# Finer spreading of the turned FFN hidden-block stores to DRAM across the gate/up and down-projection phases

A Trainium2 kernel in Tile, reviewed for correctness before it was run.

## The reference

~~~python
import numpy as np
import jax
import jax.numpy as jnp
from jax import lax
D_MODEL = 2048
BATCH = 1
SEQ = 512
DEPTH = 1
MEM_LEN = 256
EPS = 1e-6
NEG = -1e30
BIG = 1e30
NSA_HEADS = 8
NSA_KV_HEADS = 2
NSA_GROUP = NSA_HEADS // NSA_KV_HEADS
NSA_DK = 128
NSA_DV = 128
CMP_LEN = 32
CMP_STRIDE = 16
CMP_HIDDEN = 256
SEL_BLOCK = 64
SEL_TOP = 16
WINDOW = 512
NSA_QBLOCK = 64
GLA_HEADS = 4
GLA_DK = 128
GLA_DV = 256
GLA_GATE_RANK = 16
GLA_GATE_NORM = 16.0
GLA_CHUNK = 64
D_MIX = NSA_HEADS * NSA_DV + GLA_HEADS * GLA_DV
MEM_HEADS = 4
MEM_DH = 128
D_FF = -(-8 * D_MODEL // (3 * 256)) * 256
IN_SIZES = (
    NSA_HEADS * NSA_DK,
    NSA_KV_HEADS * NSA_DK, NSA_KV_HEADS * NSA_DV,
    NSA_KV_HEADS * NSA_DK, NSA_KV_HEADS * NSA_DV,
    NSA_KV_HEADS * NSA_DK, NSA_KV_HEADS * NSA_DV,
    3 * NSA_HEADS,
    GLA_HEADS * GLA_DK, GLA_HEADS * GLA_DK,
    GLA_HEADS * GLA_DV,
    GLA_GATE_RANK,
    GLA_HEADS * GLA_DV,
)
D_IN = sum(IN_SIZES)
kernel_name = 'hymba_nsa_gla_alibi_memory_block'
def rms_norm(u, g):
    uf = u.astype(jnp.float32)
    y = uf * lax.rsqrt(jnp.mean(uf * uf, axis=-1, keepdims=True) + EPS)
    return (y * g.astype(jnp.float32)).astype(u.dtype)
def alibi_slopes(n):
    return jnp.exp2(-8.0 * jnp.arange(1, n + 1, dtype=jnp.float32) / n)
def split_points():
    return np.cumsum(np.array(IN_SIZES))[:-1].tolist()
def nsa_mixer(q, k_cmp, v_cmp, k_slc, v_slc, k_win, v_win, gates,
              g_q, g_kc, g_ks, g_kw, pe_k, pe_v, w_ck1, w_ck2, w_cv1, w_cv2):
    f32 = jnp.float32
    B, T = q.shape[0], q.shape[1]
    HKV, G, QB = NSA_KV_HEADS, NSA_GROUP, NSA_QBLOCK
    n_cmp = (T - CMP_LEN) // CMP_STRIDE + 1
    n_sel = T // SEL_BLOCK
    n_top = min(SEL_TOP, n_sel)
    n_qb = T // QB
    ratio = SEL_BLOCK // CMP_STRIDE
    lead = CMP_LEN // CMP_STRIDE - 1
    tok = jnp.arange(n_cmp)[:, None] * CMP_STRIDE + jnp.arange(CMP_LEN)[None, :]
    def compress(u, pe, w1, w2):
        blk = u[:, tok] + pe[None, None, :, None, :]
        blk = blk.transpose(0, 1, 3, 2, 4).reshape(B, n_cmp, HKV, -1)
        return (jax.nn.silu(blk @ w1) @ w2).transpose(0, 2, 1, 3)
    kc = rms_norm(compress(k_cmp, pe_k, w_ck1, w_ck2), g_kc)
    vc = compress(v_cmp, pe_v, w_cv1, w_cv2)
    cmp_end = jnp.arange(n_cmp) * CMP_STRIDE + (CMP_LEN - 1)
    cmp_mid = jnp.arange(n_cmp).astype(f32) * CMP_STRIDE + 0.5 * (CMP_LEN - 1)
    r = np.arange(ratio + lead)
    st = CMP_STRIDE * (r - lead)
    ov = jnp.asarray((np.minimum(st + CMP_LEN, SEL_BLOCK) - np.maximum(st, 0)) / CMP_STRIDE, f32)
    sel_idx = jnp.arange(n_sel)[:, None] * ratio + jnp.asarray(r)[None, :]
    ksb = rms_norm(k_slc, g_ks).reshape(B, n_sel, SEL_BLOCK, HKV, NSA_DK).transpose(0, 3, 1, 2, 4)
    vsb = v_slc.reshape(B, n_sel, SEL_BLOCK, HKV, NSA_DV).transpose(0, 3, 1, 2, 4)
    pad_t = ((0, 0), (0, 0), (WINDOW, 0), (0, 0))
    kwp = jnp.pad(rms_norm(k_win, g_kw).transpose(0, 2, 1, 3), pad_t)
    vwp = jnp.pad(v_win.transpose(0, 2, 1, 3), pad_t)
    slopes = alibi_slopes(NSA_HEADS).reshape(HKV, G)
    sl5 = slopes[None, :, :, None, None]
    sl6 = slopes[None, :, :, None, None, None]
    jb = jnp.arange(n_sel)
    bi = jnp.arange(B)[:, None, None, None]
    hi = jnp.arange(HKV)[None, :, None, None]
    qn = rms_norm(q, g_q) * (NSA_DK ** -0.5)
    qs = qn.reshape(B, n_qb, QB, HKV, G, NSA_DK).transpose(1, 0, 3, 4, 2, 5)
    gs = gates.reshape(B, n_qb, QB, HKV, G, 3).transpose(1, 0, 3, 4, 2, 5)
    def block(args):
        c, qb, gb = args
        t = c * QB + jnp.arange(QB)
        s = jnp.einsum('bkgtd,bknd->bkgtn', qb, kc).astype(f32)
        vis = t[:, None] >= cmp_end[None, :]
        s = jnp.where(vis, s - sl5 * (t[:, None].astype(f32) - cmp_mid[None, :]), NEG)
        p = jax.nn.softmax(s, axis=-1)
        p = jnp.where(jnp.any(vis, axis=-1)[:, None], p, 0.0)
        o_cmp = jnp.einsum('bkgtn,bknd->bkgtd', p.astype(vc.dtype), vc)
        imp = jnp.pad(p.sum(2), ((0, 0), (0, 0), (0, 0), (lead, lead)))
        imp = jnp.einsum('bktjr,r->bktj', imp[..., sel_idx], ov)
        cur = (t // SEL_BLOCK)[:, None]
        forced = (jb == 0) | (jb == cur) | (jb == cur - 1)
        score = jnp.where(forced, BIG, jnp.where(jb <= cur, imp, NEG))
        top_s, top_i = lax.top_k(score, n_top)
        ks_g = ksb[bi, hi, top_i]
        vs_g = vsb[bi, hi, top_i]
        pos = top_i[..., None] * SEL_BLOCK + jnp.arange(SEL_BLOCK)
        tt = t[:, None, None]
        ok = (top_s > 0.5 * NEG)[..., None] & (pos <= tt)
        s = jnp.einsum('bkgtd,bktnsd->bkgtns', qb, ks_g).astype(f32)
        s = jnp.where(ok[:, :, None], s - sl6 * (tt - pos).astype(f32)[:, :, None], NEG)
        p = jax.nn.softmax(s.reshape(s.shape[:4] + (-1,)), axis=-1).reshape(s.shape)
        o_slc = jnp.einsum('bkgtns,bktnsd->bkgtd', p.astype(vs_g.dtype), vs_g)
        kw = lax.dynamic_slice_in_dim(kwp, c * QB, QB + WINDOW, axis=2)
        vw = lax.dynamic_slice_in_dim(vwp, c * QB, QB + WINDOW, axis=2)
        pos_w = c * QB - WINDOW + jnp.arange(QB + WINDOW)
        dw = t[:, None] - pos_w[None, :]
        okw = (dw >= 0) & (dw < WINDOW) & (pos_w >= 0)[None, :]
        s = jnp.einsum('bkgtd,bksd->bkgts', qb, kw).astype(f32)
        s = jnp.where(okw, s - sl5 * dw.astype(f32), NEG)
        p = jax.nn.softmax(s, axis=-1)
        o_win = jnp.einsum('bkgts,bksd->bkgtd', p.astype(vw.dtype), vw)
        return gb[..., 0:1] * o_cmp + gb[..., 1:2] * o_slc + gb[..., 2:3] * o_win
    out = lax.map(block, (jnp.arange(n_qb), qs, gs))
    return out.transpose(1, 0, 4, 2, 3, 5).reshape(B, T, NSA_HEADS, NSA_DV)
def gla_mixer(q, k, v, log_a):
    B, T, H, DK = q.shape
    DV = v.shape[-1]
    C = GLA_CHUNK
    n = T // C
    def chunks(u):
        return u.astype(jnp.float32).reshape(B, n, C, H, -1).transpose(1, 0, 3, 2, 4)
    causal = jnp.tril(jnp.ones((C, C), bool))[:, :, None]
    def step(S, inp):
        qc, kc, vc, ac = inp
        b = jnp.cumsum(ac, axis=2)
        decay = jnp.exp(jnp.where(causal, b[:, :, :, None, :] - b[:, :, None, :, :], -jnp.inf))
        attn = jnp.einsum('bhid,bhjd,bhijd->bhij', qc, kc, decay)
        o = (jnp.einsum('bhij,bhjv->bhiv', attn, vc)
             + jnp.einsum('bhid,bhdv->bhiv', qc * jnp.exp(b), S))
        b_end = b[:, :, -1:, :]
        S = (S * jnp.exp(b_end[:, :, 0, :, None])
             + jnp.einsum('bhjd,bhjv->bhdv', kc * jnp.exp(b_end - b), vc))
        return S, o
    S0 = jnp.zeros((B, H, DK, DV), jnp.float32)
    _, o = lax.scan(step, S0, (chunks(q), chunks(k), chunks(v), chunks(log_a)))
    return o.transpose(1, 0, 3, 2, 4).reshape(B, T, H, DV)
def hybrid_layer(x, mem, g_mix, w_in, b_nsa_gate, g_q, g_kc, g_ks, g_kw, pe_k, pe_v,
                 w_ck1, w_ck2, w_cv1, w_cv2, g_nsa_out, w_gk2, b_gk, g_gla_out, w_out,
                 g_cross, g_mem, w_cq, w_ck, w_cv, g_cq, g_ck, w_co, g_ffn, w_gu, w_down):
    B, T, _ = x.shape
    M = mem.shape[1]
    h = rms_norm(x, g_mix)
    (q, k_c, v_c, k_s, v_s, k_w, v_w, g_logit,
     q_l, k_l, v_l, a_l, r_l) = jnp.split(h @ w_in, split_points(), axis=-1)
    def heads(u, nh):
        return u.reshape(B, T, nh, -1)
    hkv = NSA_KV_HEADS
    gates = jax.nn.sigmoid(g_logit + b_nsa_gate).reshape(B, T, NSA_HEADS, 3)
    o_nsa = nsa_mixer(heads(q, NSA_HEADS), heads(k_c, hkv), heads(v_c, hkv), heads(k_s, hkv),
                      heads(v_s, hkv), heads(k_w, hkv), heads(v_w, hkv), gates,
                      g_q, g_kc, g_ks, g_kw, pe_k, pe_v, w_ck1, w_ck2, w_cv1, w_cv2)
    o_nsa = rms_norm(o_nsa, g_nsa_out).reshape(B, T, -1)
    log_a = jax.nn.log_sigmoid((a_l @ w_gk2 + b_gk).astype(jnp.float32)) / GLA_GATE_NORM
    o_gla = gla_mixer(heads(q_l, GLA_HEADS) * (GLA_DK ** -0.5), heads(k_l, GLA_HEADS),
                      heads(v_l, GLA_HEADS), heads(log_a, GLA_HEADS))
    o_gla = rms_norm(o_gla, g_gla_out).astype(x.dtype).reshape(B, T, -1) * jax.nn.silu(r_l)
    x = x + jnp.concatenate([o_nsa, o_gla], axis=-1) @ w_out
    hq = rms_norm(x, g_cross)
    hm = rms_norm(mem, g_mem)
    cq = rms_norm((hq @ w_cq).reshape(B, T, MEM_HEADS, MEM_DH), g_cq) * (MEM_DH ** -0.5)
    ck = rms_norm((hm @ w_ck).reshape(B, M, MEM_HEADS, MEM_DH), g_ck)
    cv = (hm @ w_cv).reshape(B, M, MEM_HEADS, MEM_DH)
    s = jnp.einsum('bthd,bmhd->bhtm', cq, ck).astype(jnp.float32)
    p = jax.nn.softmax(s, axis=-1).astype(cv.dtype)
    x = x + jnp.einsum('bhtm,bmhd->bthd', p, cv).reshape(B, T, -1) @ w_co
    hf = rms_norm(x, g_ffn)
    gg, uu = jnp.split(hf @ w_gu, 2, axis=-1)
    return x + (jax.nn.silu(gg) * uu) @ w_down
def setup_inputs(seed: int = 0) -> dict:
    key = jax.random.key(seed)
    keys = iter(jax.random.split(key, 40))
    L = DEPTH
    def nrm(shape, scale):
        return scale * jax.random.normal(next(keys), shape, jnp.float32)
    def gain(n):
        return 1.0 + nrm((L, n), 0.05)
    return {
        'x': nrm((BATCH, SEQ, D_MODEL), 1.0),
        'mem': nrm((BATCH, MEM_LEN, D_MODEL), 1.0),
        'g_mix': gain(D_MODEL),
        'w_in': nrm((L, D_MODEL, D_IN), D_MODEL ** -0.5),
        'b_nsa_gate': nrm((L, 3 * NSA_HEADS), 0.1),
        'g_q': gain(NSA_DK),
        'g_kc': gain(NSA_DK),
        'g_ks': gain(NSA_DK),
        'g_kw': gain(NSA_DK),
        'pe_k': nrm((L, CMP_LEN, NSA_DK), 0.5),
        'pe_v': nrm((L, CMP_LEN, NSA_DV), 0.5),
        'w_ck1': nrm((L, CMP_LEN * NSA_DK, CMP_HIDDEN), (CMP_LEN * NSA_DK) ** -0.5),
        'w_ck2': nrm((L, CMP_HIDDEN, NSA_DK), CMP_HIDDEN ** -0.5),
        'w_cv1': nrm((L, CMP_LEN * NSA_DV, CMP_HIDDEN), (CMP_LEN * NSA_DV) ** -0.5),
        'w_cv2': nrm((L, CMP_HIDDEN, NSA_DV), CMP_HIDDEN ** -0.5),
        'g_nsa_out': gain(NSA_DV),
        'w_gk2': nrm((L, GLA_GATE_RANK, GLA_HEADS * GLA_DK), GLA_GATE_RANK ** -0.5),
        'b_gk': nrm((L, GLA_HEADS * GLA_DK), 0.1),
        'g_gla_out': gain(GLA_DV),
        'w_out': nrm((L, D_MIX, D_MODEL), D_MIX ** -0.5),
        'g_cross': gain(D_MODEL),
        'g_mem': gain(D_MODEL),
        'w_cq': nrm((L, D_MODEL, MEM_HEADS * MEM_DH), D_MODEL ** -0.5),
        'w_ck': nrm((L, D_MODEL, MEM_HEADS * MEM_DH), D_MODEL ** -0.5),
        'w_cv': nrm((L, D_MODEL, MEM_HEADS * MEM_DH), D_MODEL ** -0.5),
        'g_cq': gain(MEM_DH),
        'g_ck': gain(MEM_DH),
        'w_co': nrm((L, MEM_HEADS * MEM_DH, D_MODEL), (MEM_HEADS * MEM_DH) ** -0.5),
        'g_ffn': gain(D_MODEL),
        'w_gu': nrm((L, D_MODEL, 2 * D_FF), D_MODEL ** -0.5),
        'w_down': nrm((L, D_FF, D_MODEL), D_FF ** -0.5),
    }
def reference(x, mem, g_mix, w_in, b_nsa_gate, g_q, g_kc, g_ks, g_kw, pe_k, pe_v,
              w_ck1, w_ck2, w_cv1, w_cv2, g_nsa_out, w_gk2, b_gk, g_gla_out, w_out,
              g_cross, g_mem, w_cq, w_ck, w_cv, g_cq, g_ck, w_co, g_ffn, w_gu, w_down):
    for l in range(DEPTH):
        x = hybrid_layer(x, mem, g_mix[l], w_in[l], b_nsa_gate[l], g_q[l], g_kc[l], g_ks[l],
                         g_kw[l], pe_k[l], pe_v[l], w_ck1[l], w_ck2[l], w_cv1[l], w_cv2[l],
                         g_nsa_out[l], w_gk2[l], b_gk[l], g_gla_out[l], w_out[l],
                         g_cross[l], g_mem[l], w_cq[l], w_ck[l], w_cv[l], g_cq[l], g_ck[l],
                         w_co[l], g_ffn[l], w_gu[l], w_down[l])
    return x
_drawn_inputs = setup_inputs
def setup_inputs(seed=0):
    import zlib
    import numpy as np
    out = dict(_drawn_inputs(seed))
    spreads = {}
    factors = {'b_nsa_gate': 3.769,
     'g_q': 2.798,
     'g_kc': 7.227,
     'g_ks': 4.789,
     'g_kw': 4.935,
     'b_gk': 3.853,
     'g_gla_out': 3.239,
     'g_cross': 8.0,
     'g_mem': 8.0,
     'g_cq': 8.0,
     'g_ck': 8.0,
     'g_ffn': 8.0}
    for name, (base, spread) in spreads.items():
        noise = np.random.default_rng([zlib.crc32(name.encode()), seed]).standard_normal(out[name].shape)
        drawn = base * np.exp(spread * noise) if base else spread * noise
        out[name] = jnp.asarray(drawn.astype(out[name].dtype))
    for name, factor in factors.items():
        out[name] = (out[name] * factor).astype(out[name].dtype)
    return out
~~~

## The kernel before

This version passed the check below.

Parts that the change does not touch are left out, as marked.

~~~python
import math
from contextlib import ExitStack
import numpy as np
import concourse.bass as bass
import concourse.tile as tile
from concourse import mybir
from concourse._compat import with_exitstack
F32 = mybir.dt.float32
F32R = mybir.dt.float32r
U32 = mybir.dt.uint32
AF = mybir.ActivationFunctionType
OP = mybir.AluOpType
AX = mybir.AxisListType
T = 512
D = 2048
KT = D // 128
MEM = 256
NT = T // 128
D_FF = 5632
NF = D_FF // 128
KP = KT // 2
NB = D_FF // 512
AHEAD = 150
EVICT = 170
NK = NF // 2
NH = 8
GH = 4
GATE_NORM = 16.0
EPS = 1e-6
HEAD_SCALE = 128.0 ** -0.5
LEVELS = (64, 32, 16, 8, 4, 2, 1)
UM = {s: (n // 5, 256 * (n % 5)) for n, s in enumerate(LEVELS)}
UM[0] = 1, 512
POFF = (0, 128, 384, 768)
PTB = 1
MIX_ORDER = (0, 1, 4, 5, 2, 3, 8, 9, 10, 11, 12, 6, 13, 14, 15, 7)
IN_ORDER = (1, 2, 8, 3, 9, 4, 10, 5, 11, 6, 12, 7, 13)
TOFF = (0, 512, 896, 1152)
W_SUM, W_NORM, W_LEVEL = 3, 2, 2
FIRST_SUM, LAST_SUM = 70, 576
WARM = 18
X_AT = ("KV", (5, 6, 9, 8, 4, 11, 0, 3, 2, 7)), ("KS", (15, 12, 13, 14)), ("q1", (1,)), ("on", (10,))
OC = "M", "M", "on", "KV"
SV = {}
# ... lines 45 to 50 left out
NSV = _n
@with_exitstack
def hybrid_block(ctx: ExitStack, tc: tile.TileContext, x_t, mem_t, sv, cmat, umask, w_a, w_r67, w_v, w_vg, w_v3,
                 w_vsw, w_gk2, w_c1, w_c2, w_out, w_cq, w_ck, w_cv, w_co, w_gu, w_down, y_t):
    nc = tc.nc
    V, S, G, PE = nc.vector, nc.scalar, nc.gpsimd, nc.tensor
    const = ctx.enter_context(tc.tile_pool(name="const", bufs=1))
    held = ExitStack()
    pool_b = held.enter_context(tc.tile_pool(name="sbb", bufs=1))
    first = ExitStack()
    pool = first.enter_context(tc.tile_pool(name="sba", bufs=1, side="right"))
    LATE = {"X", "P", "PH", "PL", "Q", "n", "e", "st", "ss", "sm", "mn", "cf"}
    dram = ctx.enter_context(tc.tile_pool(name="dram", bufs=8, space=bass.MemoryType.DRAM))
    psp = ctx.enter_context(tc.tile_pool(name="ps", bufs=1, space=bass.MemoryType.PSUM))
    def sb(shape, tag, bufs, dt=F32):
        return (pool_b if tag in LATE else pool).tile(shape, dt, name=tag, tag=tag, bufs=bufs)
# ... lines 67 to 72 left out
    ones_r = pool.tile([128, 128], F32R, name="ones_r")
    for tag, bufs in (("KV", 12), ("on", 3), ("q1", 2), ("rs", 1)):
        sb([128, 512], tag, bufs)
    cm = pool.tile([128, 640], F32, name="cm")
    vc = pool.tile([96, 256], F32R, name="vc")
# ... lines 78 to 80 left out
    def bank(tag):
        return psp.tile([128, 512], F32, name=tag, tag=tag, bufs={"mm": 3, "s": 2, "t": 2, "o": 1}[tag])
    BUFS = {"X": 32, "KV": 12, "M": 4, "Q": 4, "st": 6, "e": 2, "q1": 2, "n": 3, "on": 3, "rs": 1, "ss": 1}
# ... lines 84 to 88 left out
    class Flows:
        def __init__(self):
            self.now, self.live, self.marks = 0, [], []
        def start(self, gen):
            f = [0, gen]
            self.live.append(f)
            self.step(f)
        def step(self, f):
# ... lines 97 to 100 left out
        def tick(self):
            self.now += 1
            while self.marks and self.marks[0][0] <= self.now:
                self.marks.pop(0)[1]()
            for f in list(self.live):
# ... lines 106 to 110 left out
        def drain(self):
            self.until(lambda: not self.live)
    flows = Flows()
    td = [dram.tile([128, 2048], F32, name="td", tag="td", bufs=NK) for kp in range(NK)]
    def add_quarters(j, accumulate):
        dst = [td[i % NK][:, 1024 * (i // NK):1024 * (i // NK) + 1024] for i in (j, j - NK)]
        def go():
# ... lines 118 to 121 left out
            tc.add_manual_dep(i.ins, last_mm[0].ins.name,
                              mybir.DependencyInfo(mybir.DependencyClass.Sync, mybir.DependencyReason.DATA),
                              reason="in its turn")
        return go
    gu0 = [dram.tile([128, 2048], F32, name="gu0", tag="gu0", bufs=KP) for kp in range(KP)]
    def add_block(kp, k):
        d = gu0[kp]
        def go():
# ... lines 130 to 135 left out
            tc.add_manual_dep(i.ins, last_mm[0].ins.name,
                              mybir.DependencyInfo(mybir.DependencyClass.Sync, mybir.DependencyReason.DATA),
                              reason="in its turn")
        return go
    turns = [((2 * j + k + 0.5) / (4 * NK), add_quarters(j, k)) for j in range(2 * NK) for k in range(2)]
    turns += [((4 * kp + k + 0.9) / (4 * KP), add_block(kp, k)) for kp in range(KP) for k in range(4)]
    turns.sort(key=lambda t: t[0])
    for n, (_, go) in enumerate(turns):
        flows.marks.append((FIRST_SUM + n * (LAST_SUM - FIRST_SUM) // len(turns), go))
    last_split = []
    def behind(*instructions):
# ... lines 147 to 156 left out
    def split_row(src, gain=None, tag="X"):
        pair = row(tag, F32R), row(tag, F32R)
        split(*pair, src, gain)
        return pair
    class Weights:
        def __init__(self, src, cols, cut=1024, ahead=400, raws=(), step=1024):
# ... lines 163 to 178 left out
        def load(self):
# ... lines 180 to 184 left out
            for c in self.pieces(p)[1]:
                split(hi[:, c], lo[:, c], raw[:, c])
            self.parts.append((hi, lo))
        def __call__(self, a, n):
            if a // self.cut == len(self.parts):
# ... lines 190 to 193 left out
    def mm3(ps, lhs, rhs, start, stop, again=False):
        mm(ps, lhs[0], rhs[0], start=start, stop=False, skip_group_check=again)
        mm(ps, lhs[0], rhs[1], start=False, stop=False, skip_group_check=again)
        mm(ps, lhs[1], rhs[0], start=False, stop=stop, skip_group_check=again)
    def part(pair, a, n):
        return pair[0][:, a:a + n], pair[1][:, a:a + n]
    def view(t, at, *dims):
        return bass.AP(tensor=t.tensor, offset=t.offset + at, ap=[list(t.ap[0])] + [list(d) for d in dims])
# ... lines 202 to 205 left out
    held_vecs = const.tile([128, 192], F32, name="vecs")
    vecs = held_vecs[:, :NSV]
    ident = const.tile([128, 128], F32, name="ident")
    gates = pool.tile([128, NT, 24], F32, name="gates")
    fold = pool.tile([128, 64], F32, name="fold")
# ... lines 211 to 217 left out
    ones = pool.tile([128, 64], F32, name="ones")
# ... lines 219 to 248 left out
    def token_norm_col(ss, n, tiles, more=None):
        ps = bank("s")
        for i in range(tiles):
            if more is None:
                mm(ps[:, i:i + 1], ss[:, 128 * i:128 * i + 128], one, start=True, stop=True)
            else:
                for k, t in enumerate((ss, more)):
                    mm(ps[:, i:i + 1], view(t, 256 * (i // 2) + i % 2, (2, 128)), one, start=k == 0, stop=k == 1)
        rc = const.tile([128, 8], F32, name="rc", tag="rc", bufs=4)[:, :tiles]
        inv_rms(rc, ps[:, :tiles], n, const.tile([128, 32], F32, name="rt", tag="rt", bufs=1)[:, :tiles])
# ... lines 259 to 284 left out
    def natural(src, lhs, cols, n, before=None, after=None, tags=("mm", "mm", "o", "mm"), each=1):
        banks_ = [bank(tags[i]) for i in range(n // each)]
        acc = [banks_[i // each][:, cols * (i % each):cols * (i % each) + 512 // each] for i in range(n)]
        for kq in range(4):
# ... lines 289 to 291 left out
            for k in range(4):
                kt = 4 * kq + k
                for i in range(n):
                    mm3(acc[i][:, :cols], lhs(kt, i), w(cols * k, cols), start=kt == 0 and i % each == 0,
                        stop=kt == KT - 1 and i % each == each - 1)
                    if i % 2:
                        flows.tick()
# ... lines 299 to 301 left out
    def natural_end(acc, a, b, r, dst):
        out = []
        for i, t in enumerate(acc):
            d = dst(i)
            out.append(d)
            if isinstance(d, tuple):
                split(*d, t[:, a:b], r[:, i:i + 1])
# ... lines 309 to 319 left out
    def load_mem(kt):
# ... lines 321 to 323 left out
        t = mem_rows[kt]
        pair = row("X", F32R), row("X", F32R)
        for k in range(2):
            p = part(pair, MEM * k, MEM)
            split(*p, t[:, MEM * k:MEM * k + MEM], vec("g_mem", kt + k))
            mg.append(p)
        squares.append(t)
    def add_squares(ss):
        while squares:
# ... lines 333 to 349 left out
    def keep(t, tag, bufs):
        d = dram.tile([128, 512], F32, name=tag, tag=tag, bufs=bufs)
        G.dma_start(d, t)
        return d
    def spill(t):
        d = dram.tile([128, 512], F32, name="spill")
# ... lines 356 to 362 left out
    def mem_values(acc):
        while "col" not in mem:
            yield 1
        for i, t in enumerate(natural_end(acc, 0, 512, mem["col"], lambda i: row("Q"))):
            memkv["v", i] = spill(t)
    def mem_keys(acc):
# ... lines 369 to 379 left out
        for i in range(2):
            V.tensor_scalar(sc[:, 4 * i:4 * i + 4], sc[:, 4 * i:4 * i + 4], r[:, i:i + 1], None, op0=OP.mult)
            t = row("Q")
            V.tensor_mul(t.rearrange("p (h d) -> p h d", d=128), acc[i].rearrange("p (h d) -> p h d", d=128),
                         sc[:, 4 * i:4 * i + 4, None].to_broadcast([128, 4, 128]))
            rows.append(t)
        yield 8
        for a in range(2):
# ... lines 388 to 398 left out
    for kq in range(4):
# ... lines 400 to 408 left out
        if kq:
            with tc.high_priority(offset=20):
                for n, w in enumerate((wv, wk, wv, wk)):
                    w.load()
                    if n == 1:
# ... lines 414 to 435 left out
    def load_x(kt):
        xr = row("st")
        with tc.high_priority(offset=100):
            nc.sync.dma_start(xr, x_t[:, kt, :])
        xg.append(split_row(xr, vec("g_mix", kt)))
        if kt == 0:
            S.activation(ss, xr, AF.Square)
# ... lines 443 to 459 left out
    acc_3 = natural(w_v3, x_lhs, 256, NT, tags=("t", "t"), each=2)
    flows.until(lambda: "col" in norm)
    rs, rc = norm["row"], norm["col"]
    rc2 = small("rc2", 1)[:, :NT]
# ... lines 464 to 490 left out
    def gate_logits(acc):
# ... lines 492 to 514 left out
        norm["ga"] = ga
    flows.until(lambda: turned[0])
    v23 = [value_row(i) for i in range(NT)]
    natural_end(acc_3, 0, 256, rc, lambda i: half(v23[i], 256))
    acc = natural(w_vg, x_lhs, 296, NT, tags=("s", "s", "o", "t"))
    natural_end(acc, 40, 296, rc, lambda i: half(v23[i], 0))
    flows.start(gate_logits(acc))
    flows.start(turn_values(v23, "t"))
    vl.append(v23)
    V.tensor_add(fold, ident[:, :64], ident[:, 64:])
    mix = [None] * KT
    glas = []
    def gla_head(h, qk):
# ... lines 528 to 633 left out
        for m in range(2):
            o = bank("t" if m else "o")
            col = 256 * (h % 2) + 128 * m
            for j in range(NT):
                v = vl[h // 2][j][:, col:col + 128]
                mm(o[:, 128 * j:128 * j + 128], v, at[:, 128 * j:128 * j + 128], start=j == 0, stop=j in (0, 3))
                if j < 3:
                    n = 128 * (3 - j)
                    mm(o[:, 128 * j + 128:512], v, at[:, off[j]:off[j] + n], start=j == 0, stop=False)
            os.append(o)
            yield 1
        sq, s1 = row("on"), row("on")
# ... lines 646 to 651 left out
        for m in range(2):
            t = row("st")
            for d, a in ((t[:, :256], 0), (view(t, 383, (128, 2), (-1, 128)), 256)):
                f = (lambda x: x) if a == 0 else (lambda x: x.rearrange("p (j i) -> p j i", i=128))
                V.scalar_tensor_tensor(d, f(os[m][:, a:a + 256]), vec("g_gla", m), f(r[:, a:a + 256]), op0=OP.mult,
                                       op1=OP.mult)
            mix[8 + 2 * h + m] = spill(t)
    for h in range(GH):
        qk = []
        flows.start(gla_head(h, qk))
        for j, scale in ((2 * h, HEAD_SCALE), (2 * h + 1, 1.0)):
            ps, t = in_tile(j), row("Q")
            V.scalar_tensor_tensor(t[:, :256], ps[:, :256], scale, rs[:, :256], op0=OP.mult, op1=OP.mult)
            V.scalar_tensor_tensor(view(t, 383, (128, 2), (-1, 128)), ps[:, 256:].rearrange("p (j i) -> p j i", i=128),
                                   scale, rs[:, 256:].rearrange("p (j i) -> p j i", i=128), op0=OP.mult, op1=OP.mult)
            qk.append(t)
    def compress_blocks(us, pe, lu):
        blk = row("e").rearrange("p (l n) -> p l n", n=64)
# ... lines 670 to 677 left out
        for a in range(0, 8, 4):
            t = row("Q", F32R)
            t4 = t.rearrange("p (l r n) -> p l r n", r=2, n=64)
            split(t4[:, :, 0], t4[:, :, 1], blk[:, a:a + 4])
            halves.append(t)
        return halves
    def compress_unit(acc, which, lu, halves):
        w = Weights(w_c1[which, lu], 2048)
        for l in range(8):
# ... lines 687 to 689 left out
            high = (acc[:64, :256], halves[l // 4][:, c:c + 64], lo)
            first, last = lu == 0 and l == 0, lu == 3 and l == 7
            for i, m in enumerate((both, high) if first else (high, both)):
                mm(*m, start=first and i == 0, stop=last and i == 1)
            if l % 4 == 3:
                flows.tick()
# ... lines 696 to 714 left out
    def short_rows(n):
        us = []
        for kv in range(2):
            ps = in_tile(n + kv)
            u = row("KV")
            V.tensor_mul(u, ps, rs)
            us.append(u)
        return us
    c2 = row("st").rearrange("p (a m d) -> p a m d", a=2, m=2)
# ... lines 724 to 758 left out
    for b in range(2):
        for kv in range(2):
            pair = compress_blocks(us, "pe_k", 2 * b + kv)
            ps = in_tile(12 + 2 * b + kv)
            keys[b][kv] = (row("KV", F32R), row("KV", F32R)) if b else (wide(F32R), wide(F32R))
            flows.start(finish(head_norm(ps, rs, vec(("g_ks", "g_kw")[b]), part(keys[b][kv], 0 if b else 32, T)),
                               ("k", b, kv)))
            compress_unit(acc, 0, 2 * b + kv, pair)
    flows.start(finish(compressed_keys(acc), "kc"))
    def nsa_head(h, ps):
# ... lines 769 to 786 left out
        yield W_NORM
        while not {"kc", ("k", 0, kv), ("k", 1, kv)} <= done or h and ("s", h - 1) not in done:
            yield 1
        sm = triple("sm")
# ... lines 791 to 814 left out
        for b in range(2):
            p = sb([128, 1280], "P", 2)
            ps_.append(p)
            for i in range(NT):
                n = 128 * (i + 1)
# ... lines 820 to 822 left out
                q = part(qn, 128 * i, 128)
                c = 32 if b == 0 and i < 3 else 0
                mm3(s[:, :c + n], q, part(keys[b][kv], 0 if b or c else 32, c + n), start=True, stop=True)
                if c and i == 0:
                    mm3(s[:, 160:192], part(qn, 384, 128), part(keys[0][kv], 0, 32), start=True, stop=True)
                    visible(3, s[:, 160:192])
# ... lines 829 to 839 left out
        done.add(("s", h))
        while "vc" not in done or h and ("a", h - 1) not in done:
            yield 1
        pct = bank("t")
# ... lines 844 to 849 left out
        for b in range(2):
# ... lines 851 to 858 left out
            def weigh(j):
                n = 128 * (NT - j)
                mm3(o[:, 128 * j:], part(vsw[j], 256 * b + 128 * kv, 128), part(pt, TOFF[j], n),
                    start=False, stop=b == 1 and j == NT - 1)
            turn(0)
            yield 2
# ... lines 865 to 885 left out
    pairs = []
    acc = natural(w_vsw, x_lhs, 512, NT, lambda kq: pairs.append(compress_blocks(us, "pe_v", kq)),
                  lambda kq: compress_unit(acc_c, 1, kq, pairs[kq]))
    vsw = natural_end(acc, 0, 512, rc, lambda i: (row("KV", F32R), row("KV", F32R)))
    flows.start(finish(compressed_values(acc_c), "vc"))
    def swish_gate(m, ps):
# ... lines 892 to 929 left out
    for m in range(KT):
# ... lines 931 to 945 left out
        else:
            sq = row("n")
            S.activation(sq, xs[m], AF.Square)
            V.tensor_add(ss, ss, sq)
        x1g.append(split_row(xs[m], vec("g_cross", m)))
    oc = []
    rc = []
    def cross_norm(ss):
        yield 1
        r = token_norm_col(ss, D, NT)
        r2 = const.tile([128, 8], F32, name="rc", tag="rc", bufs=4)[:, :4]
        V.tensor_mul(r2, r, r)
        rc.extend((r, r2))
    def cross_head(h, ps):
# ... lines 960 to 979 left out
        for a in range(2):
# ... lines 981 to 990 left out
            for i in range(2):
                j = 2 * a + i
                pi = p[:, MEM * i:MEM * i + MEM]
                V.tensor_scalar(pi, pi, mn[:, 1, j:j + 1], None, op0=OP.mult)
            halves.append(p)
        yield 6 if h == 3 else 4
        pts = []
        for b in range(2):
# ... lines 999 to 1002 left out
            pt = sb([128, 1280], ("PH", "PL")[b], PTB, F32R)
            pts.append((pt[:, :512], pt[:, 512:1024]))
            split(*pts[b], tp)
        yield 2 if h == 3 else 1
        o = bank("o")
        for b in range(2):
            mm3(o, part(cvp[b], 128 * h, 128), pts[b], start=b == 0, stop=b == 1)
        pair = row(OC[h], F32R), row(OC[h], F32R)
        split(*pair, o)
        oc.append(pair)
    flows.start(cross_norm(ss))
    for h in range(4):
# ... lines 1015 to 1021 left out
    for m in range(4):
        if m == 3:
            ps4.append(bank("s"))
        for h in range(3):
            flows.until(lambda: len(oc) > h)
            co_part(ps4[m], m, (h,))
            flows.tick()
# ... lines 1029 to 1033 left out
    def open_pool(names, **side):
        p = ctx.enter_context(tc.tile_pool(name="s" + names[0], bufs=1, reuse_waits="tile", **side))
# ... lines 1036 to 1038 left out
    def sb2(tag, dt=F32):
        return pools2[tag].tile([128, COLS2.get(tag, 512)], dt, name=tag, tag=tag, bufs=BUFS2[tag])
# ... lines 1041 to 1050 left out
    ssd = [dram.tile([128, 512], F32, name="ss", tag="ss", bufs=2) for _ in range(2)]
    combos, x2d = [], []
    def begin_combos(m, x):
        if m % 2 == 0:
            combos.append(sb2("PB"))
        both = combos[-1]
        S.activation(view(both, 512 * (m % 2), (256, 2), (128, 2), (1, 128)), view(x, 0, (256, 2), (1, 2), (2, 128)),
# ... lines 1058 to 1063 left out
    def sums(kp):
        def go():
            t = combos[kp][2]
            a0, a1, b0, b1, s1 = [t[:, 256 * i:256 * i + 256] for i in range(5)]
# ... lines 1068 to 1073 left out
            split(*rest, t)
        return go
    def factor(kp, a, i):
        return part(combos[kp][a > 1], 256 * (0, 1, 3, 4, 0, 1, 2)[a] + 128 * i, 128)
# ... lines 1078 to 1090 left out
    def unsummed(kp):
        for banks, a in ((b1, 0), (bp, 1)):
            product(banks, kp, a, wa[kp][a], kp == 0, kp == KP - 1, False)
    spare = [row("rs"), row("q1")]
    def square(m):
# ... lines 1096 to 1105 left out
    for m in range(KT):
# ... lines 1107 to 1113 left out
        if m % 4 == 0:
            x2d.append(dram.tile([128, 2048], F32, name="x2", tag="x2", bufs=4))
        if m % 2 and m < 13:
            co.append(Weights(w_co[m // 2 + 2], 1024, ahead=60))
        begin_combos(m, x)
        S.dma_start(x2d[-1][:, 512 * (m % 4):512 * (m % 4) + 512], x)
# ... lines 1120 to 1125 left out
        square(m)
    unsummed(KP - 1)
    first.close()
    open_pool(("T2", "qh", "raw", "ql", "pad"), side="right")
    open_pool(("C", "H", "HR"))
    kept = [None] * KP
    def weights_1(n, kp):
        raw = sb1("raw")
# ... lines 1134 to 1147 left out
        b = split_cols(raw, 1024, 512)
        return part(a, 0, 512), part(b, 0, 512), part(a, 512, 512)
    def weights_b(kp):
        raw = sb1("raw")
        nc.sync.dma_start(raw[:, :1536], gu0[kp][:, 512:2048])
        b = split_cols(raw, 1024, 512)
        a = split_cols(raw, 0, 1024)
        return part(b, 0, 512), part(a, 0, 512), part(a, 512, 512)
    def weights_c(kp):
        raw = sb1("HR" if kp % 2 else "raw")
        nc.sync.dma_start(raw[:, 0:512], gu0[kp][:, 0:512])
        nc.sync.dma_start(raw[:, 512:1024], w_gu[0, kp, :, 512:1024])
        a = split_cols(raw, 0, 1024)
        return part(a, 0, 512), part(a, 512, 512)
    PHASE_1 = (4, 0, 5, 3)
    PHASE_2 = (1, 2, 6)
    def phase(load, banks, plan, middle, last, fresh, ahead, extra, fence=(), between=None):
        ws = {}
        def weights(kp):
            with tc.high_priority(offset=AHEAD if kp > 1 else ahead), behind(*(fence if kp == 2 else ())):
                ws[kp] = load(kp)
        weights(0)
        if between:
            fence = between()
        weights(1)
        head = [(p, kp) for p in range(len(plan)) for kp in range(2)]
        for p, kp in sorted(head, key=lambda h: h[1]) if between else head:
            product(banks[p], kp, plan[p], ws[kp][p], fresh and kp == 0, False, not fresh)
        for kp in range(2, KP):
            weights(kp)
            for p in last if kp == KP - 1 else middle:
                product(banks[p], kp, plan[p], ws[kp][p], False, kp == KP - 1, not fresh)
            for go in extra.get(kp, ()):
                go()
    GRP = [range(g, min(g + 2, NB)) for g in range(0, NB, 2)]
    hd = [dram.tile([7 * 128, 512 * len(g)], F32, name="h", tag=f"h{g[0]}", bufs=1) for g in GRP]
    PIECE = 2, 3, 1, 0, 5, 4, 6
    def put_h(n, p, src, groups):
        d = hd[n // 2].rearrange("(x r) c -> r x c", r=32)
        x = src.shape[1] // 128
        for a in groups:
            c = 512 * (n % 2) + 128 * a
            i = G.dma_start(d[:, 4 * p:4 * p + x, c:c + 128],
                            src[32 * a:32 * a + 32].rearrange("r (x c) -> r x c", c=128))
            tc.add_manual_dep(i.ins, last_mm[0].ins.name,
                              mybir.DependencyInfo(mybir.DependencyClass.Sync, mybir.DependencyReason.DATA),
                              reason="in its turn")
    def turn(h, n):
        t = None
        def begin():
            nonlocal t
            t = sb1("T2")
            for i, x in enumerate(quarters(h)):
                V.transpose(view(t, 1024 * (i < 2) + i % 2, (64, 2), (128, 8), (2, 32)), x)
            ey, oy, ex, ox = quarters(t)
            bx, ay, by = quarters(h)[:3]
            V.tensor_sub(bx, ex, ey)
            V.tensor_sub(ey, ey, oy)
            V.tensor_sub(ay, ey, ex)
            V.tensor_add(by, ox, ay)
        steps = {3: [begin]}
        for k in range(4):
            pair = range(2 * (k % 2), 2 * (k % 2) + 2)
            steps[4 + k] = [lambda k=k, pair=pair: put_h(n, *((4, h[:, :1536]) if k < 2 else (0, t)), pair)]
        return steps
    rc2 = None
    hs = None
    def norm_2():
        nonlocal rc2
        ss = quarters(hs)[2:]
        for t, d in zip(ss, ssd):
            G.dma_start(t, d)
        with tc.issue_after(last_mm[0].ins):
            rc2 = token_norm_col(ss[0], D, NT, ss[1])
        n2 = const.tile([128, 8], F32, name="rc", tag="rc", bufs=4)[:, :NT]
        V.tensor_scalar(n2, rc2, -1.0, None, op0=OP.mult)
        rc2 = rc2, n2
    fence = ()
    for n in range(NB):
        if n == 0:
            hs = sb2("H")
            u, c11 = [sb2("C") for _ in range(2)], quarters(hs)[:2]
            def evict_unsummed():
                with tc.high_priority(offset=EVICT), behind(*last_split):
                    for i in range(2):
                        fa = S.copy(u[i], b1[i])
                    for i in range(2):
                        fv = V.tensor_add(c11[i], u[i], bp[i])
                b3.extend((bank("t"), bank("t")))
                return fa, fv
            def last_sums(kp):
                def go():
                    with behind(*last_split):
                        sums(kp)()
                return go
            bu, b2, b3 = [bank("mm"), bank("mm")], [bank("mm"), bank("o")], []
            phase(weights_b, (bu, b2, b3), (4, 5, 3), (1, 2, 0), (0, 1, 2), True, AHEAD,
                  {2: [last_sums(KP - 2)], 3: [last_sums(KP - 1)], KP - 3: [norm_2]}, (),
                  evict_unsummed)
        else:
            b1 = c11 = [bank("mm"), bank("mm")]
            bu = [bank("s"), bank("s")]
            b2 = [bank("t"), bank("t")]
            b3 = [bank("mm"), bank("o")]
            phase(lambda kp: weights_1(n, kp), (bu, b1, b2, b3), PHASE_1, (2, 3, 1, 0), (1, 0, 2, 3), True, AHEAD, {},
                  fence)
            u = [sb2("C") for _ in range(2)]
        c22 = [sb2("C") for _ in range(2)]
        with tc.high_priority(offset=EVICT):
            for i in range(2):
                if n:
                    fa = S.copy(u[i], b1[i])
                V.tensor_sub(u[i], u[i], bu[i])
            for i in range(2):
                V.tensor_add(c22[i], u[i], b2[i])
            for i in range(2):
                fv = V.tensor_add(c22[i], c22[i], b3[i])
        extra = {}
        if n:
            extra = turn(hs, n - 1)
        if n == 0:
            phase(weights_c, (b2, b3), (2, 6), (0, 1), (0, 1), False, AHEAD, {}, (fv,))
        else:
            phase(lambda kp: weights_2(n, kp), (b1, b2, b3), PHASE_2, (1, 0, 2), (0, 1, 2), False, AHEAD, extra,
                  (fa, fv))
        if n:
            hs = sb2("H")
        g1, g2 = quarters(hs)[:2], quarters(hs)[2:]
        with tc.high_priority(offset=EVICT):
            for i in range(2):
                fa = S.activation(g1[i], c11[i], AF.Silu, scale=rc2[0][:, i:i + 1])
            for i in range(2):
                V.tensor_add(g2[i], u[i], b2[i])
            for i in range(2):
                fv = V.tensor_add(u[i], u[i], b3[i])
        fence = fa, fv
        for i in range(2):
            S.activation(g2[i], g2[i], AF.Silu, scale=rc2[0][:, 2 + i:3 + i])
        for i in range(2):
            V.scalar_tensor_tensor(g1[i], u[i], rc2[1][:, i:i + 1], g1[i], op0=OP.mult, op1=OP.mult)
        for i in range(2):
            V.scalar_tensor_tensor(g2[i], c22[i], rc2[1][:, 2 + i:3 + i], g2[i], op0=OP.mult, op1=OP.mult)
    STEPS = ((6,), (0, 3), (4, 5), (1, 2))
    quad = [(i, j) for i in range(2) for j in range(2)]
    groups, dw = {}, {}
    todo, raws = [(s, g) for s in range(4) for g in range(len(GRP))], {}
    def tiles_of(i):
        step, g = todo[i]
        n = 512 * len(GRP[g])
        return g, n, [STEPS[step][r:r + 1024 // n] for r in range(0, len(STEPS[step]), 1024 // n)]
    def fetch_h(i, r):
        g, n, tiles = tiles_of(i)
        if r < len(tiles):
            raws[i, r] = sb2("HR")
            for k, a in enumerate(tiles[r]):
                p = 128 * PIECE[a]
                nc.sync.dma_start(raws[i, r][:, n * k:n * k + n], hd[g][p:p + 128])
    def split_h(i, r):
        g, n, tiles = tiles_of(i)
        if r < len(tiles):
            hi, lo = sb2("PB", F32R), sb2("PB", F32R)
            b = n * len(tiles[r]) // 512
            with behind(last_mm[0]):
                split(*[view(t, 0, (64, 4 * b), (256 * b, 2), (1, 64)) for t in (hi, lo)],
                      view(raws[i, r], 0, (128, 4 * b), (64, 2), (1, 64)))
            for k, a in enumerate(tiles[r]):
                groups[a, g] = (hi, lo), 256 * k, 256 * b
    FETCH = ({1: (6, 0), 2: (6, 1), 5: (7, 0), 6: (7, 1), 9: (5, 0), 11: (8, 0), 12: (8, 1), 16: (9, 0), 20: (9, 1)},
             {1: (4, 0), 2: (4, 1), 4: (5, 0), 6: (6, 0), 8: (6, 1), 10: (7, 0), 12: (7, 1), 14: (8, 0), 16: (8, 1),
              18: (9, 0), 20: (9, 1)})
    SPLIT = ({3: (6, 0), 4: (6, 1), 7: (7, 0), 8: (7, 1), 11: (5, 0), 13: (8, 0), 15: (8, 1), 19: (9, 0)},
             {2: (3, 1), 3: (4, 0), 4: (4, 1), 7: (5, 0), 9: (6, 0), 11: (6, 1), 13: (7, 0), 15: (7, 1), 17: (8, 0),
              19: (8, 1), 20: (9, 0)})
    def move_h(step, kp):
        for plan_, go in ((SPLIT, split_h), (FETCH, fetch_h)):
            i, r = plan_[step > 0].get(kp, (99, 0))
            if i + 6 * step < len(todo):
                go(i + 6 * step, r)
    def load_w(step, kp):
        with tc.high_priority(offset=AHEAD):
# ... lines 1328 to 1342 left out
            if step % 2:
                V.tensor_add(y, x, y)
            w.append(split_cols(raw, 1024, 1024))
            if step == 2:
                w.reverse()
# ... lines 1348 to 1351 left out
    def down_product(step, r, kp, which):
        pair, c, odd = groups[STEPS[step][r], kp // 4]
        c += odd * (kp % 2) + 256 * (kp // 2 % 2)
        fresh = (step, r) != (2, 0)
        for x in which:
            i, j = quad[x]
            mm3(banks[r][x], part(pair, c + 128 * i, 128), part(dw[step, kp][r], 512 * j, 512),
                start=fresh and kp == 0, stop=kp == NK - 1, again=not fresh)
    res = {}
    def turn_x2(m):
# ... lines 1362 to 1368 left out
        ps = bank("t")
        for i in range(NT):
            PE.transpose(ps[:, 128 * i:128 * i + 128], x2p[m][:, 128 * i:128 * i + 128], ident)
        for i in range(NT):
            S.copy(res[i // 2, b][2 * (i % 2) + j][:, 128 * (m % 4):128 * (m % 4) + 128], ps[:, 128 * i:128 * i + 128])
    def store(x, a, b):
        i, j = quad[x]
        c = 1024 * b + 512 * j
        nc.sync.dma_start(y_t[2 * a + i, :, c:c + 512], res[a, b][x])
    def gather(op, a, b, src, x, last=False):
        op(res[a, b][x], res[a, b][x], src[x])
        if last:
            store(x, a, b)
    def gather_all(*steps):
        for s in steps:
            for x in range(4):
                gather(*s[:4], x, *s[4:])
    ADD, SUB = V.tensor_add, V.tensor_sub
    SETS = ("mm", "o", "t", "t"), ("s", "s", "mm", "mm")
    banks = [None, [bank(t) for t in SETS[1]]]
    for g in range(len(GRP) - 1):
        fetch_h(g, 0)
        split_h(g, 0)
    pending = []
    x2p = {}
    def load_x2(m):
        x2p[m] = sb2("PA")
        nc.sync.dma_start(x2p[m], x2d[m // 4][:, 512 * (m % 4):512 * (m % 4) + 512])
    for step, plan in enumerate(STEPS):
        rs_ = range(len(plan))
        for kp in range(NK):
            if step or kp % 2 == 0:
                load_w(step, kp)
            if kp == 1:
                for s in pending:
                    gather_all(s)
                if step == 0:
                    banks[0] = banks[1]
                elif step == 2:
                    banks[1] = [bank(t) for t in SETS[1]]
                else:
                    banks = [[bank(t) for t in SETS[r]] for r in rs_]
            if kp in (1, NK - 1):
                for r in rs_ if kp == 1 else reversed(rs_):
                    for x in range(4):
                        for k in (kp - 1, kp):
                            down_product(step, r, k, (x,))
                        if step == 3 and kp == NK - 1:
                            gather(ADD, *((0, 0), (1, 0))[r], banks[r], x, True)
            elif 1 < kp < NK - 2:
                for r in rs_:
                    down_product(step, r, kp, range(4))
            if step == 0 and kp % 2 and 7 <= kp < 23:
                for m in (kp - 7, kp - 6):
                    turn_x2(m)
            if step == 0 and kp % 2 == 0 and kp < 16:
                for m in (kp, kp + 1):
                    load_x2(m)
            if step == 0 and kp == 3:
                last_turn = turn(hs, NB - 1)
            if step == 0 and 3 <= kp < 8:
                for go in last_turn[kp]:
                    go()
            move_h(step, kp)
        if step == 0:
            pending = [(ADD, 0, 1, banks[0])]
        elif step == 1:
            pending = [(ADD, 0, 0, banks[0]), (ADD, 0, 1, banks[1]), (ADD, 1, 1, banks[1])]
        elif step == 2:
            u = quarters(sb2("H"))
            for x in range(4):
                S.copy(u[x], banks[0][x])
            pending = [(SUB, 1, 1, banks[1]), (ADD, 1, 0, banks[1]),
                       (SUB, 1, 1, u, True), (SUB, 0, 1, u, True), (ADD, 1, 0, u)]
_OUT = (4, 128, 2048)
def _a_tiles(w):
    k, n = w.shape
    return np.ascontiguousarray(w.reshape(k // 128, 128, n // 128, 128).transpose(2, 1, 0, 3)).reshape(
        n // 128, 128, k)
def _b_group(w):
    return np.ascontiguousarray(w.reshape(4, 4, 128, w.shape[1]).transpose(0, 2, 1, 3)).reshape(4, 128, -1)
def _constants():
    f = np.float32
    p = np.arange(128)
    cm = np.zeros((128, 896), f)
    cm[:, 768:] = np.eye(128, dtype=f)[::-1]
    cm[:, 0:128] = np.eye(128, dtype=f)
    d = p[:, None] + 384 - np.arange(512)[None, :]
    cm[:, 128:640] = np.where(d >= 0, d, 1e33)
    t = p[:, None, None] + 128 * np.arange(4)[None, :, None]
    n = np.arange(32)[None, None, :]
    cd = np.where((t >= 16 * n + 31) & (n < 31), t - (16 * n + 15.5), 1e33)
    cm[:, 640:768] = cd.reshape(128, 128)
    j, i = p[:, None], p[None, :]
    um = np.zeros((128, 1920), np.uint32)
    um[:, 1792:] = j == i
    for s in LEVELS:
        n, b, _ = np.meshgrid(np.arange(128 // s), np.arange(2), np.arange(s), indexing="ij")
        t, a = UM[s]
        um[:, 1280 * t + a:1280 * t + a + 256] = (
            (j // (2 * s) == (n % (64 // s)).reshape(1, -1)) & (j // s % 2 == b.reshape(1, -1)))
    return cm, um
def _pack(inputs):
    a = {k: np.asarray(v) for k, v in inputs.items()}
    f = np.float32
    w_in = a["w_in"][0]
    cols = {}
    o = 0
    for name, n in (("q", 1024), ("k_c", 256), ("v_c", 256), ("k_s", 256), ("v_s", 256), ("k_w", 256), ("v_w", 256),
                    ("g", 24), ("q_l", 512), ("k_l", 512), ("v_l", 1024), ("a_l", 16), ("r_l", 1024)):
        cols[name] = w_in[:, o:o + n]
        o += n
    tiles = []
    for h in range(GH):
        tiles += [cols["q_l"][:, 128 * h:128 * h + 128], cols["k_l"][:, 128 * h:128 * h + 128]]
    for name in ("k_c", "v_c", "k_s", "k_w", "q"):
        tiles.append(cols[name])
    tiles.append(cols["r_l"][:, :768])
    w_a = _a_tiles(np.concatenate(tiles, axis=1))
    v_l = cols["v_l"]
    w_vg = _b_group(np.concatenate([cols["a_l"], cols["g"], v_l[:, 512:768]], axis=1))
    w_gk2 = np.zeros((3, 32, 512), f)
# ... lines 1491 to 1493 left out
    sv = np.zeros((128, NSV), f)
    def put(name, v):
        s = SV[name]
        sv[:, s[0]:s[1]] = v
    for name in ("g_mix", "g_cross", "g_mem", "g_ffn", "g_q", "g_kc", "g_ks", "g_kw", "b_gk", "g_cq", "g_ck"):
        put(name, col(a[name][0]))
    put("g_nsa", col(a["g_nsa_out"][0]))
    put("g_gla", col(a["g_gla_out"][0]))
    put("b_gate", a["b_nsa_gate"])
    put("pe_k", a["pe_k"][0].T)
    put("pe_v", a["pe_v"][0].T)
    put("eps", 1e-6)
    put("one", 1.0)
    put("valid", (np.arange(128)[:, None] + 128 * np.arange(4)[None, :] >= 31).astype(f))
    def c1(w):
        return np.ascontiguousarray(w.reshape(4, 8, 128, 256).transpose(0, 2, 1, 3)).reshape(4, 128, 2048)
    def c2(w):
        return w.reshape(2, 128, 128).transpose(1, 0, 2)
    gu = a["w_gu"][0]
    g4 = gu.reshape(KP, 2, 128, 2, NB, 512)
    wgu = np.ascontiguousarray(np.stack([g4[:, 1, :, 0], g4[:, 1, :, 1], g4[:, 0, :, 1], g4[:, 0, :, 0]], axis=2)
                               .transpose(3, 0, 1, 2, 4)).reshape(NB, KP, 128, 2048)
    dn = a["w_down"][0]
    wdn = np.ascontiguousarray(dn.reshape(NK, 2, 128, 2, 1024).transpose(1, 3, 0, 2, 4)).reshape(4, NK, 128, 1024)
# ... lines 1518 to 1531 left out
def kernel(**inputs):
# ... lines 1533 to 1536 left out
    args = [nc.dram_tensor(k, v.shape, mybir.dt.from_np(v.dtype), kind="ExternalInput").ap()
            for k, v in arrays.items()]
    args.append(nc.dram_tensor("out_0_dram", _OUT, F32, kind="ExternalOutput").ap())
# ... lines 1540 to 1544 left out
~~~

## The change

After each gate/up block, `turn` transposes and combines the hidden tile, and `put_h` writes the pieces to the DRAM tiles `hd` for the down projection. The change splits the four two-group stores into eight single-group stores and schedules them with a table of `kp` steps, so the GpSimd queue carries a smoother load beside the weight streams. The last two stores of a block move past the end of its phase, to the start of the next block's first phase. The final block has its own slower table, which runs through step 0 of the down projection.

~~~diff
--- before.py
+++ after.py
@@ -1204,13 +1204,15 @@
             V.tensor_sub(bx, ex, ey)
             V.tensor_sub(ey, ey, oy)
             V.tensor_sub(ay, ey, ex)
             V.tensor_add(by, ox, ay)
+        def put(k):
+            put_h(n, *((4, h[:, :1536]) if k < 4 else (0, t)), (k % 4,))
         steps = {3: [begin]}
-        for k in range(4):
-            pair = range(2 * (k % 2), 2 * (k % 2) + 2)
-            steps[4 + k] = [lambda k=k, pair=pair: put_h(n, *((4, h[:, :1536]) if k < 2 else (0, t)), pair)]
+        for k, kp in enumerate(TURN_LAST if n == NB - 1 else TURN):
+            steps.setdefault(kp, []).append(lambda k=k: put(k))
         return steps
+    TURN, TURN_LAST = (4, 4, 5, 5, 6, 7, 8, 8), (4, 5, 6, 7, 8, 9, 10, 11)
     rc2 = None
     hs = None
     def norm_2():
         nonlocal rc2
@@ -1245,8 +1247,10 @@
                   {2: [last_sums(KP - 2)], 3: [last_sums(KP - 1)], KP - 3: [norm_2]}, (),
                   evict_unsummed)
         else:
             b1 = c11 = [bank("mm"), bank("mm")]
+            for go in extra.get(KP, ()):
+                go()
             bu = [bank("s"), bank("s")]
             b2 = [bank("t"), bank("t")]
             b3 = [bank("mm"), bank("o")]
             phase(lambda kp: weights_1(n, kp), (bu, b1, b2, b3), PHASE_1, (2, 3, 1, 0), (1, 0, 2, 3), True, AHEAD, {},
@@ -1425,10 +1429,10 @@
                 for m in (kp, kp + 1):
                     load_x2(m)
             if step == 0 and kp == 3:
                 last_turn = turn(hs, NB - 1)
-            if step == 0 and 3 <= kp < 8:
-                for go in last_turn[kp]:
+            if step == 0 and kp >= 3:
+                for go in last_turn.get(kp, ()):
                     go()
             move_h(step, kp)
         if step == 0:
             pending = [(ADD, 0, 1, banks[0])]
~~~

## The check

The check is the build for the chip, then a run in the instruction-level simulator with its race detector on. The run must end, and the outputs must be finite and agree with the reference within bounds. The ways it can end:

A. it passes
B. a data race: two accesses to the same memory (SBUF, PSUM or DRAM) that nothing orders, a PSUM bank conflict among them
C. a semaphore race: a wait that different increments can meet, or an increment or clear that is not ordered with a wait and can change what the wait sees
D. deadlock or hang: instructions wait on each other for ever, whether the build finds the cycle, the simulator stops, or the run times out
E. NaN or inf turns up in an output or on the way
F. wrong values: finite, but they differ from the reference by more than the check allows
G. a read of memory that was never written or still holds another tile's data, or an access out of bounds
H. the build refuses the kernel: no space, an operand or instruction that the hardware rules do not allow, or a check of the builder such as low-precision accumulation
I. the chip stops the program with an error

## The review, before the run

**Coverage of the stores (least trusted).** Each `turn(h, n)` must issue eight `put(k)`: k = 0..3 for `h[:, :1536]` at p = 4, and k = 4..7 for `t` at p = 0, one 32-row group each. `TURN = (4, 4, 5, 5, 6, 7, 8, 8)` puts k = 6 and 7 under key 8.

`KP = KT // 2 = 8`, and `phase` calls `extra.get(kp, ())` only inside `for kp in range(2, KP)`, that is kp = 2..7. Key 8 therefore runs only through the new line `for go in extra.get(KP, ())`, which sits in the `else` branch of the following block.

`NB = 5632 // 512 = 11`, so the block loop runs n = 0..10.
- n = 1 sees the empty dict left by n = 0.
- n = 2..10 flush the leftovers of turns 0..8.
- At n = 10, `extra = turn(hs, 9)`. Here 9 is not `NB - 1`, so it takes `TURN` and has a key 8.
- There is no block 11, and nothing shown after the loop reads `extra`. `last_turn = turn(hs, NB - 1)` covers only block 10.

So puts 6 and 7 of block 9 are never issued.

**What is missing.** Block 9 lies in `hd[4]` (blocks 8 and 9) at column base 512. Groups 2 and 3 of `t` go to columns 512 + 256 .. 1023. With p = 0 and 16 column blocks of 32 rows, that is rows 0..511, pieces 0 to 3. A 512 × 256 region of `hd[4]` is never written. Its tag `h8` has one buffer and no earlier tile, so no old data lies there either.

**Who reads it.** `PIECE = 2, 3, 1, 0, 5, 4, 6`. Step 0 uses factor 6 (piece 6), which comes from the p = 4 stores, all issued by kp 5. Step 1 uses factors 0 and 3, which are pieces 2 and 0. `FETCH[1]` at kp 1 gives `(4, 0)`, so i = 10 and g = 4. `fetch_h` then reads `hd[4][256:384]` across 1024 columns, including the unwritten 768..1023.

The simulator holds NaN there. If the read is not refused, the NaN goes through `split_h` into `groups`, the step 1 matmuls and `y_t`. Tile orders existing writes before this read, but it cannot supply a write that was never issued.

**Final block's table.** `TURN_LAST` ends at kp 11, inside `NK = 22`, and the guard is now `kp >= 3` with `.get`. `fetch_h(5, 0)` at kp 9 reads piece 6 of `hd[5]`, whose four stores were issued at kp 4..7. The `t` pieces of `hd[5]` are first read in step 1. Safe.

**Deferred stores and slots.** The stores that cross into the next block read only `t`. The next `sb1("T2")` comes after those stores in program order. The `h` stores end at kp 5, before `hs = sb2("H")` is replaced. Safe.

**Closures.** `put` reads `t` from its `turn` call after `begin` has set it at step 3. `lambda k=k` binds k. `TURN` is assigned before any call. Safe.

**Layout.** `(k % 4,)` with the unchanged `put_h` gives the same destinations as the old pairs, without overlap. Safe.

**Ordering.** Each store still takes a Sync dependency on `last_mm[0]`, an already issued matmul, so no cycle appears. The deferred stores follow the previous block's last matmul.

**PSUM and numerics.** Calling `go()` after the two `bank("mm")` calls changes no bank use or first-write order, since the stores touch only SBUF and DRAM. The arithmetic is unchanged.

The failure comes from reading never-written DRAM. It could instead be reported as a NaN.

Chances: A 3%, B 2%, C 1%, D 2%, E 37%, F 4%, G 50%, H 1%, I 0%.

Forecast: G.

## The result

The version produced NaN or inf.

~~~text
NonfiniteError: h_9413 has 32768 nan elements, 25%
~~~

## The repair

A later version passed the same check. Against the failing version:

~~~diff
--- before.py
+++ after.py
@@ -1285,18 +1285,20 @@
             for i in range(2):
                 fv = V.tensor_add(u[i], u[i], b3[i])
         fence = fa, fv
         for i in range(2):
             S.activation(g2[i], g2[i], AF.Silu, scale=rc2[0][:, 2 + i:3 + i])
         for i in range(2):
             V.scalar_tensor_tensor(g1[i], u[i], rc2[1][:, i:i + 1], g1[i], op0=OP.mult, op1=OP.mult)
         for i in range(2):
             V.scalar_tensor_tensor(g2[i], c22[i], rc2[1][:, 2 + i:3 + i], g2[i], op0=OP.mult, op1=OP.mult)
+    for go in extra[KP]:
+        go()
     STEPS = ((6,), (0, 3), (4, 5), (1, 2))
     quad = [(i, j) for i in range(2) for j in range(2)]
     groups, dw = {}, {}
     todo, raws = [(s, g) for s in range(4) for g in range(len(GRP))], {}
     def tiles_of(i):
         step, g = todo[i]
         n = 512 * len(GRP[g])
         return g, n, [STEPS[step][r:r + 1024 // n] for r in range(0, len(STEPS[step]), 1024 // n)]
     def fetch_h(i, r):
~~~

## Why

**The fault.** Two of the eight stores of FFN block 9 are never issued, and the down projection reads the DRAM they should have filled. Three lines combine.

- `TURN, TURN_LAST = (4, 4, 5, 5, 6, 7, 8, 8), (4, 5, 6, 7, 8, 9, 10, 11)` puts `put(6)` and `put(7)` under key 8.
- `for kp in range(2, KP):` in `phase` stops at 7, since `KP = KT // 2` is 8. `extra.get(kp, ())` never meets key 8 there.
- `for go in extra.get(KP, ()):` does run key 8, but only inside the block loop, in the `else` branch of the next block.

**The trips.** `NB` is 5632 // 512 = 11, so n runs 0..10. At n = 1 `extra` is the empty dict left by n = 0. At n = 2..10 the flush issues the leftovers of blocks 0..8.

Later in n = 10, `extra = turn(hs, n - 1)` builds block 9's steps. Since 9 is not `NB - 1`, it takes `TURN`. The loop then ends, and no printed line of the failing version reads `extra` again. Block 10 goes through `last_turn` and its own table, which ends at kp 11, inside the loop over `NK = 22`.

**What stays unwritten.** In `put_h`, n = 9 selects `hd[4]`, and `c = 512 * (n % 2) + 128 * a` gives columns 768 and 896 for groups 2 and 3. With p = 0 and the 16 column blocks of `t`, the rows are 0..511. Columns 768..1023 of pieces 0 to 3 are therefore never written.

**The message.** `fetch_h` reads 128 rows of a two-block group at a time, which is 128 × 1024 = 131072 elements. The unwritten quarter is 128 × 256 = 32768. That is exactly "32768 nan elements, 25%", and the `hd` tiles carry `name="h"`. It does not match the whole tile: 512 × 256 missing out of 896 × 1024 would be about 14%.

In code order the first such read is at kp 1 of step 1: `FETCH[1]` gives `(4, 0)`, so i = 10, which is step 1, group 4, factor 0, piece 2. Before step 1 only piece 6 of `hd[4]` is read, which comes from the p = 4 stores. Those of block 9 were all issued at kp 4 and 5.

**The repair.** The whole repair is `for go in extra[KP]:` with `go()` after the block loop. There `extra` is still block 9's dict, and its key 8 holds `put(6)` and `put(7)`. Both store the same `t` as before, ahead of `last_turn` and of every step 1 fetch in code order. The missing data is now written, so this is a cure and does not merely silence the check. No other line differs between the failing and the passing version.

**Not settled.** The message does not say which fetch raised it. Four reads of `hd[4]`, for factors 0, 3, 1 and 2, would each give the same count.

## On a chip

Yes. Two stores are missing from the program itself, so a chip would feed whatever those DRAM bytes held into the down-projection matmuls, and `y_t` would be wrong unless they happened to hold the right values, possibly without any error. This rests on the code; no run on a chip is shown.

## The review in hindsight

The review found the cause and the place. The deciding step was to set key 8 against `range(2, KP)` and `NB = 11`, and to notice that "There is no block 11, and nothing shown after the loop reads `extra`." It also derived the 256 unwritten columns of `hd[4]` and the fetch at i = 10. The 25% in the message is those columns out of 1024.

It chose the wrong letter, G at 50% over E at 37%. What went wrong is the order of likelihood behind "The failure comes from reading never-written DRAM. It could instead be reported as a NaN." Both sentences are true, but it put a report of the unwritten read above a report of the NaN.

One of its own findings pointed the other way. It wrote "The simulator holds NaN there". Here only the NaN fill was left to show the fault.

## What to carry to other kernels

When work is moved past the end of a loop trip into the start of the next one, count the last trip: its leftovers need a flush after the loop. Compare every key of a schedule table with the range that actually looks it up, because a key that no lookup reaches is skipped in silence. When a NaN message gives a count and a share, divide them to get the size of the access, then match that size to the loads in the code.
